# A change to a kernel

A Trainium2 kernel in raw Bass. Each change is traced through the code before it is run; then its result is given, and at the end why.

## The inputs

From the reference program:

~~~python
D_MODEL = 1024
BATCH = 1
SEQ = 256
DEPTH = 2
N_A = DEPTH // 2
N_B = DEPTH - N_A
D_FF = 2816
LRU_WIDTH = D_MODEL
LRU_BLOCKS = 4
LRU_BW = LRU_WIDTH // LRU_BLOCKS
CONV_W = 4
LRU_C = 8.0
N_HEADS = 16
HEAD_DIM = 64
D_ATTN = N_HEADS * HEAD_DIM
Q_BLOCK = 128
EPS = 1e-6
GRID_W = 64
CTX_LEN = 256
FOUR_GROUPS = 4
FOUR_GC = D_MODEL // 8
FOUR_WIDTH = FOUR_GROUPS * FOUR_GC
NA_HEADS = 8
NA_HEAD_DIM = D_MODEL // 16
NA_WIDTH = NA_HEADS * NA_HEAD_DIM
NA_WIN_ROWS = 8
NA_WIN_COLS = 16
POOL_SIZES = (2, 4, 8, 16)
POOL_GC = D_MODEL // len(POOL_SIZES)
MLP_HIDDEN = 4 * D_MODEL
N_MOD = 6
RMS_EPS = 1e-6
N_EVEN = (DEPTH + 1) // 2
N_ODD = DEPTH // 2
_drawn_inputs = setup_inputs
def setup_inputs(seed=0):
    out = dict(first_inputs(seed))
    for name, value in second_inputs(seed + 1).items():
        if name != "x":
            out[name + "_2"] = value
    return out
def setup_inputs(seed=0):
    import zlib
    import numpy as np
    out = dict(_drawn_inputs(seed))
    spreads = {}
    factors = {'ffn1_norm': 8.0,
     'mix_norm': 4.568,
     'a_b_r': 8.0,
     'a_b_i': 8.0,
     'kv_norm': 5.112,
     'k_norm': 8.0,
     'q_norm': 8.0,
     'ffn2_norm': 8.0,
     'norm1_g_2': 7.466,
     'norm2_g_2': 14.7,
     'q_norm_g_2': 24.853,
     'k_norm_g_2': 8.0,
     'rpb_2': 64.0,
     'pool_scale_2': 28.168}
    for name, (base, spread) in spreads.items():
        noise = np.random.default_rng([zlib.crc32(name.encode()), seed]).standard_normal(out[name].shape)
        drawn = base * np.exp(spread * noise) if base else spread * noise
        out[name] = __import__('jax').numpy.asarray(drawn.astype(out[name].dtype))
    for name, factor in factors.items():
        out[name] = (out[name] * factor).astype(out[name].dtype)
    return out
~~~

## The kernel

This version passes the check below. Parts that the changes do not touch are left out, as marked.

~~~python
from contextlib import ExitStack
import numpy as np
from concourse import bass, mybir
F32 = mybir.dt.float32
F32R = mybir.dt.float32r
ALU = mybir.AluOpType
ACT = mybir.ActivationFunctionType
AX_X = mybir.AxisListType.X
P = 128
D = 1024
T = 256
NC = D // P
FF = 2816
FFS = FF // P
MLP = 4096
MLS = MLP // P // 2
CONV = 4
HD = 64
EPS = 1e-6
NMOD = 6
BIG = -1e30
UNIT = 1024
RING = 8
AHEAD = 6
LAG = 2
GROUPS = [(0, 0), (0, 1), (0, 4), (0, 5), (0, 2), (0, 3), (0, 6), (0, 7), (0, 8), (0, 9), (0, 10), (0, 11)]
GROUPS += [(1, _n) for _n in range(12)]
HOME = {"ffn0": range(0, 4), "ffn1": range(4, 8), "ffn2": range(8, 13), "ffn3": range(13, 18), "mlp0": range(18, 24),
        "mlp1": range(24, 24)}
# ... lines 30 to 37 stand in the diff
    _lag, _wide = (LAG, 1) if _name[:3] == "ffn" else (1, 2)
    ORDER[_name] = []
    for _j, _m in enumerate(_mods):
        ORDER[_name] += [("up", _j)] * 2 + [("mod", _j)] * _m
# ... lines 42 to 50 left out
AT = {}
_n = 0
for _name, _count in PHASES:
    AT[_name] = _n
    _n += len(ORDER[_name]) if _name in ORDER else _count
UNITS = _n
assert UNITS % RING == 0
def unit_at(name, kind, j):
    return AT[name] + ORDER[name].index((kind, j))
def end_of(name):
    return AT[name] + len(ORDER[name])
MOD_UNIT = {}
for _name, _groups in HOME.items():
    _m = [n for n, (kind, _) in enumerate(ORDER[_name]) if kind == "mod"]
    for _i, _p in enumerate(_m):
        MOD_UNIT[AT[_name] + _p] = (_groups[_i // 4], _i % 4)
# ... lines 67 to 73 stand in the diff
    if _q:
        MOD_BACK[_c] = _c - max(c for c in MOD_UNIT if c < _c)
# ... lines 76 to 78 left out
SMALL = ["ffn1_0", "ffn1_1", "mix_0", "mix_1", "kv", "ffn2_0", "ffn2_1", "n1_0", "n1_1", "n2_0", "n2_1",
         "cw0", "cw1", "cw2", "cw3", "cb", "br", "bi", "lam", "pscale"]
COL = {n: NC * i for i, n in enumerate(SMALL)}
COL["cond"] = NC * len(SMALL)
COL["bmod"] = COL["cond"] + 2 * NC
# ... lines 84 to 91 stand in the diff
TY = {n: NC * i for i, n in enumerate(["cond", "cond2", "negabs", "e", "den", "q", "q2", "poly", "sp4", "nsp4", "relu",
                                       "G1", "Gc", "G2", "H1", "H2", "Gp", "s", "na", "na_rest", "tok", "tok_scale", "s_third", "brh", "bih", "kcol", "kh", "kh1", "kh2", "kh3",
                                       "ky", "ky1", "ky2", "ky3"])}
OPS = {n: i for i, n in enumerate("ffn0 mix0 y ffn1 kv ffn2 mix1 att ffn3 even mixed mlp0 mlp1".split())}
# ... lines 96 to 102 left out
DVE_SUMS = {n: i for i, n in enumerate(n for n in NORMS if n not in PE_SUMS and n not in POOL_SUMS)}
ROOTS = {n: i for i, n in enumerate(n for n in NORMS if n != "ffn2")}
TS = T + 2
KCOL = 300
# ... lines 107 to 113 stand in the diff
I_UNITS = [AT["gates"] + _n for _n in (5, 7)]
STEPS = {"ffn0": 0, "ffn1": FFS, "ffn2": 2 * FFS, "ffn3": 3 * FFS, "mlp0": 4 * FFS, "mlp1": 4 * FFS + MLS}
class Signals:
    def __init__(self, sem):
# ... lines 118 to 128 left out
        self.lo_ready = sem("lo_ready")
# ... lines 130 to 142 left out
        self.up_scaled = sem("up_scaled")
# ... lines 144 to 149 left out
        self.hid_hi_ready = sem("hid_hi_ready")
        self.hid_ready = sem("hid_ready")
# ... lines 152 to 160 stand in the diff
        self.lam_ready = sem("lam_ready")
        self.conv_first = sem("conv_first")
# ... lines 163 to 192 left out
        self.q_turned = sem("q_turned")
        self.q_out = sem("q_out")
# ... lines 195 to 248 left out
def build(nc, stream, x_in, ctx_in, small, consts, late, poolmat, tab, out):
    with ExitStack() as es:
        def sb(name, cols, dt=F32):
            return es.enter_context(nc.sbuf_tensor(name, [P, cols], dt))
# ... lines 253 to 261 left out
        nrm = sb("nrm", 1024)
        prm = sb("prm", NSMALL)
        cst = sb("cst", NCONST)
        mod_t = sb("mod", 2 * NMOD * NC * 2)
# ... lines 266 to 271 stand in the diff
        u_lo = u_lo_t[:, :].rearrange("p (k t) -> p k t", k=NC)
# ... lines 273 to 275 left out
        hid_hif = hid_hi_t[:, :].bitcast(F32).rearrange("p (s t) -> p s t", s=2)
# ... lines 277 to 283 stand in the diff
        mod_acc = [buf[0][:, 0:512], buf[0][:, 512:1024]]
        ctx_acc = [buf[0][:, 1024:1536], buf[0][:, 1536:2048]]
# ... lines 286 to 290 left out
        q_tok = [[buf[0][:, 1024:1536], buf[0][:, 1536:2048]], [buf5[:, 1536:2048], buf[3][:, 1536:2048]]]
# ... lines 292 to 299 stand in the diff
            return t[:, :].rearrange("p (k t) -> p k t", k=k)
        def col(name, k=0, n=1):
            return prm[:, COL[name] + k:COL[name] + k + n]
# ... lines 303 to 308 left out
        def half(b):
# ... lines 310 to 314 left out
        def sem(name):
            return es.enter_context(nc.semaphore(name))
        S = Signals(sem)
# ... lines 318 to 321 left out
        def _(sp):
            sp.dma_start(prm[:, :], small).then_inc(S.params_in, 16)
            def load(pair, src, i=0):
                slot = pair % (RING // 2)
                sp.dma_start(raw[:, 2 * slot * UNIT:2 * (slot + 1) * UNIT], src).then_inc(raw_landed[slot], 16)
            for pair in range(RING // 2):
# ... lines 328 to 331 left out
                if pair == 1:
                    sp.dma_start(cst[:, 0:CC["tri"]], consts[:, 0:CC["tri"]]).then_inc(S.consts_in, 16)
            with sp.Fori(1, UNITS // RING) as i:
                for slot in range(RING // 2):
                    sp.wait_ge(S.lo_ready, RING * i + 2 * slot + 2 - RING)
# ... lines 337 to 339 left out
        def _(pool):
            gp = nc.gpsimd
            def sum_squares(n):
                m = POOL_SUMS[NORMS[n]]
                for b in range(1, 4):
# ... lines 345 to 347 left out
                    a = buf[4][:, half(0)]
# ... lines 349 to 361 stand in the diff
                    pool.wait_ge(S.mixed_lo, 4)
                    pool.dma_start(buf[4][:, 0:TABW], tab[1]).then_inc(tab_in[1], 16)
                if name == "pool":
# ... lines 365 to 370 stand in the diff
        def _(act):
# ... lines 372 to 383 left out
            def pump_to(last):
                while nxt[0] <= min(last, UNITS - 1):
                    split_hi(nxt[0])
                    nxt[0] += 1
# ... lines 388 to 393 left out
            def square(n, src, b):
                if b == 0 and n:
                    act.wait_ge(S.ms_psum, n)
                sc.activation(buf[4][:, half(b)], src[:, half(b)], ACT.Square).then_inc(S.sq_ready, 1)
# ... lines 398 to 422 left out
            def swiglu(name):
                c0, h0 = AT[name], STEPS[name]
                def hidden(j):
                    act.wait_ge(S.up_scaled, h0 + j + 1)
                    sc.activation(sil, t2[:, 0:T], ACT.Silu).then_inc(S.gated, 1)
                    act.wait_ge(S.hid_f32, h0 + j + 1)
# ... lines 429 to 451 left out
            def sqrelu(name):
                c0, h0 = AT[name], STEPS[name]
                assert nxt[0] == c0 + AHEAD + 2
                last = min(end_of(name) + 4, UNITS)
                def hidden(j):
                    act.wait_ge(S.up_scaled, h0 + (3 if j == 1 else j + 1))
# ... lines 458 to 462 left out
                    act.wait_ge(S.hid_f32, h0 + j + 1)
                    if j == 2:
                        act.wait_ge(S.first_down, 1 if name == "mlp0" else 2)
# ... lines 466 to 494 left out
            swiglu("ffn0")
# ... lines 496 to 501 stand in the diff
                    sc.activation(xc[:, k, :], pad[:, k, 0:T], ACT.Identity, bias=col("cb", k), scale=col("cw0", k))\
# ... lines 503 to 518 left out
            def r_tanh(n):
                if n == 0:
                    act.wait_ge(S.ms_psum, NRM["ffn0"] + 1)
# ... lines 522 to 528 left out
            def mult_root(b):
                act.wait_ge(S.lru_m2, b + 1)
                sc.activation(buf[4][:, half(b)], buf[4][:, half(b)], ACT.Sqrt).then_inc(S.lru_sqrt, 1)
            def gelu(b):
                act.wait_ge(S.acc_read, 4 * RD["gate"] + b + 1)
                sc.activation(buf[1][:, half(b)], buf[1][:, half(b)], ACT.Gelu_apprx_tanh).then_inc(S.gelu_done, 1)
# ... lines 535 to 589 left out
            act.wait_ge(S.ms_psum, NRM["ffn1"] + 1)
            for b in range(4):
                act.wait_ge(S.acc_ready, 4 * ACC["k"] + b + 1)
                sc.activation(buf[4][:, half(b)], psum[:, b, :], ACT.Square).then_inc(S.k_sq, 1)
# ... lines 594 to 596 left out
            for b in range(4):
                act.wait_ge(S.k_turned, b + 1)
                sc.activation(buf[1][:, half(b)], psum[:, b, :], ACT.Identity, scale=col("kg")).then_inc(S.k_out, 1)
# ... lines 600 to 620 left out
            def q_channels(h):
                for b in (2 * h, 2 * h + 1):
                    act.wait_ge(S.q_turned, b + 1)
                    sc.activation(buf[0][:, half(b)], psum[:, b, :], ACT.Identity, scale=col("qg")).then_inc(S.q_out, 1)
            sc.preload_act_table_set("natural_log_exp_and_others")
            q_squares(0)
            pump_to(AT["wo"] + 1)
            q_roots(0)
            pump_to(AT["wo"] + 3)
            q_channels(0)
            def decay_terms(g):
                act.wait_ge(S.z_masked, g + 1)
                if g >= 3:
# ... lines 634 to 672 left out
            act.wait_ge(S.ms_psum, NRM["ffn3"] + 1)
            for j in range(4):
                act.wait_ge(S.acc_ready, 4 * ACC["k2"] + j + 1)
                sc.activation(buf[4][:, half(j)], psum[:, 4 + j, :], ACT.Square).then_inc(S.k2_sq, 1)
# ... lines 677 to 680 left out
            for m in range(4):
                act.wait_ge(S.k2_turned, m + 1)
                sc.activation(buf[1][:, half(m)], psum[:, 4 + m, :], ACT.Identity, scale=col("kg2")).then_inc(S.k2_out, 1)
            pump_to(AT["v2"] + 2)
            for tt in range(2):
                act.wait_ge(S.acc_ready, 4 * ACC["fq2"] + tt + 1)
                sc.activation(buf[4][:, half(tt)], psum[:, tt, :], ACT.Copy).then_inc(S.f_out, 1)
# ... lines 688 to 704 left out
            for b in range(2):
                act.wait_ge(S.acc_read, 4 * RD["fq2"] + 2 * b + 2)
                sc.activation(buf[0][:, half(b)], buf[0][:, half(2 + b)], ACT.Square).then_inc(S.q2_sq, 1)
# ... lines 708 to 723 left out
            for b in range(2):
                sc.activation(buf[0][:, half(2 + b)], psum[:, 4 + b, :], ACT.Identity, scale=col("qg2")).then_inc(S.q2_out, 1)
# ... lines 726 to 731 left out
            def na_turn(i):
# ... lines 733 to 736 left out
                dst = pt[hh].rearrange("p (k q) -> p k q", k=4)[:, :, qt * P:(qt + 1) * P]
                sc.activation(dst, psum[:, 6, :].rearrange("p (k q) -> p k q", k=4), ACT.Copy).then_inc(S.na_tout, 1)
# ... lines 739 to 743 left out
            for kt in range(2):
                act.wait_ge(S.acc_ready, 4 * ACC["v2"] + kt + 1)
                sc.activation(buf[3][:, half(kt)], psum[:, kt, :], ACT.Copy).then_inc(S.v2_out, 1)
# ... lines 747 to 761 left out
            pump_to(AT["mlp0"] + AHEAD + 1)
# ... lines 763 to 769 stand in the diff
                    act.wait_ge(S.x_turned, 2 * h + qt + 1)
                    sc.activation(buf[4][:, half(2 * h + qt)], psum[:, 4 + 2 * h + qt, :], ACT.Square,
# ... lines 772 to 799 left out
            for b in range(4):
                act.wait_ge(S.acc_read, 4 * RD["mlp1"] + b + 1)
                act.dma_start(out[:, half(b)], x_t[:, half(b)]).then_inc(S.out_done, 16)
        @block.vector
        def _(dve):
# ... lines 805 to 807 left out
            def link(ins):
                chain[0] += 1
                ins.then_inc(S.dve_chain, 1)
                dve.wait_ge(S.dve_chain, chain[0])
            def split_lo(c):
# ... lines 813 to 817 left out
                ve.tensor_tensor(w_lo[:, u], raw[:, u], w_hi[:, u].bitcast(F32), ALU.subtract).then_inc(S.lo_ready, 1)
# ... lines 819 to 827 left out
            def modulate(c, g, q):
# ... lines 829 to 831 left out
                if q == 0 and MOD_FREE[g]:
                    dve.wait_ge(S.mod_summed, MOD_FREE[g])
# ... lines 834 to 840 stand in the diff
                if q:
                    dve.wait_ge(S.lo_ready, c - MOD_BACK[c] + 1)
                mac_done(accumulate(acc, w[0], 2 * q, 0))
# ... lines 844 to 852 left out
                ins.then_inc(S.lo_ready, 1)
            def pump_to(last):
                while nxt[0] <= min(last, UNITS - 1):
                    split_lo(nxt[0])
                    nxt[0] += 1
# ... lines 858 to 945 left out
            def swiglu(name):
                c0, h0 = AT[name], STEPS[name]
                def hidden(j):
                    dve.wait_ge(S.up_ready, h0 + j + 1)
                    ve.tensor_tensor(t2.rearrange("p (k t) -> p k t", k=2), bank2(UP_BANK[j]), over2(rstd[:, :]),
                                     ALU.mult).then_inc(S.up_scaled, 1)
                    dve.wait_ge(S.gated, h0 + j + 1)
                    ve.tensor_tensor(h32[:, 0:T], sil, t2[:, T:2 * T], ALU.mult).then_inc(S.hid_f32, 1)
                    dve.wait_ge(S.hid_hi_ready, h0 + j + 1)
                    ve.tensor_tensor(ff_lo[:, j % 4, :], h32[:, 0:T], ff_hif[:, j % 4, :], ALU.subtract)\
                      .then_inc(S.hid_ready, 1)
# ... lines 957 to 969 stand in the diff
                cx = ck(buf[3])
# ... lines 971 to 973 left out
                if k:
# ... lines 975 to 996 stand in the diff
                c0, h0 = AT[name], STEPS[name]
                assert nxt[0] == c0 + AHEAD + 2
                last = min(end_of(name) + 4, UNITS)
                def scaled(j, dst, shift, bank):
                    dve.wait_ge(S.up_ready, h0 + j + 1)
                    ve.tensor_copy(ty(shift, n=2).unsqueeze(2), psum[:, bank:bank + 2, T:T + 1])
                    ve.tensor_tensor(dst.rearrange("p (k t) -> p k t", k=2), psum[:, bank:bank + 2, 0:T],
                                     over2(rstd[:, :]), ALU.mult).then_inc(S.up_scaled, 1)
                def hidden(j):
                    par = j % 2
                    t = third if j == 2 else t2
                    if j == 2:
                        dve.wait_ge(S.hid_ready, h0 + 2)
                    else:
                        scaled(j, t2, "s", 4 + 2 * par)
                    dve.wait_ge(S.relu_done, h0 - STEPS["mlp0"] + j + 1)
                    ve.tensor_tensor(h32, t, t, ALU.mult).then_inc(S.hid_f32, 1)
                    dve.wait_ge(S.hid_hi_ready, h0 + j + 1)
                    ve.tensor_tensor(hid_lo[:, par, :], h32, hid_hif[:, par, :], ALU.subtract).then_inc(S.hid_ready, 1)
                for j in range(MLS):
                    hidden(j)
                    if j == 0:
                        scaled(2, third, "s_third", 2)
                        pump_to(c0 + RING)
                    elif j == 1:
                        pump_to(c0 + 5 + RING)
                    else:
# ... lines 1024 to 1031 stand in the diff
                    ve.tensor_scalar(ck(buf[1])[:, k, :], buf[0][:, 1024 + (k // 2) * T:1024 + (k // 2 + 1) * T], part(1, 0, k),
                                     None, ALU.mult)
# ... lines 1034 to 1047 left out
                add_squares("start", b)
            pump_to(7)
# ... lines 1050 to 1056 stand in the diff
            pump_to(AT["rec"] + 7 + 3)
            pump_to(AT["gates"] + 6)
# ... lines 1059 to 1142 left out
            pump_to(AT["ffn1"] + AHEAD - 1)
            update_and_operand("wout", "ffn1", "ffn2_0", 1.0)
            pump_to(AT["ffn1"] + 7)
# ... lines 1146 to 1154 stand in the diff
            ve.scalar_tensor_tensor(ty("Gc", n=NC), part(0, 1, c=1), 1.0, col("n1_0", n=NC), ALU.add, ALU.mult)\
              .then_inc(S.kv_scale, 1)
            gain_operand_lo("ffn2", "ffn1_1")
# ... lines 1158 to 1165 left out
            for b in range(4):
                dve.wait_ge(S.k_sq, b + 1)
                ve.tensor_reduce(ty("kh", 8 * b, 8), by_heads(buf[4][:, half(b)]), mybir.AxisListType.X, ALU.add).then_inc(S.k_sum, 1)
            dve.wait_ge(S.k_sum, 4)
            for tt in range(2):
                h = ty("kh", 16 * tt, 16)
                ve.tensor_scalar(h, h, 1.0 / HD, ty("kcol", 2 + tt), ALU.mult, ALU.add).then_inc(S.k_ms, 1)
# ... lines 1173 to 1176 left out
            for b in range(4):
                ve.tensor_tensor(by_heads(buf[0][:, half(b)]), by_heads(psum[:, b, :]),
                                 ty("ky", 8 * b, 8).unsqueeze(2).broadcast_to([P, 8, HD]), ALU.mult).then_inc(S.acc_read, 1)
            pump_to(AT["ffn2"] + AHEAD - 1)
            for b in range(4):
                acc_ready("v", b)
                ve.tensor_scalar(buf[2][:, half(b)], psum[:, 4 + b, :], ty("kcol", b // 2), None, ALU.mult).then_inc(S.acc_read, 1)
# ... lines 1184 to 1195 left out
            dve.wait_ge(S.ms_psum, NRM["ffn2"] + 1)
# ... lines 1197 to 1202 left out
            def q_means(h):
                dve.wait_ge(S.q_sum, 2 * h + 2)
                for tt in range(2):
                    t = ty("kh", 16 * h + 8 * tt, 8)
                    ve.tensor_scalar(t, t, 1.0 / HD, ty("kcol", 2 + tt), ALU.mult, ALU.add).then_inc(S.q_ms, 1)
# ... lines 1208 to 1272 left out
            pump_to(AT["ffn3"] + AHEAD - 1)
            update_and_operand("wo", "ffn3", "ffn2_1", 1.0)
            pump_to(AT["ffn3"] + 7)
# ... lines 1276 to 1282 stand in the diff
            scale_gain("G2", 0, 4, "n2_0")
            scale_gain("H1", 1, 1, "n1_1")
            link(ve.tensor_tensor(ty("Gp", n=NC), part(1, 2), col("pscale", n=NC), ALU.mult))
            pump_to(AT["f2"] + 3)
            pump_to(AT["q2"] + 1)
            for j in range(4):
                dve.wait_ge(S.k2_sq, j + 1)
                ve.tensor_reduce(ty("kh", 8 * j, 8), by_heads(buf[4][:, half(j)]), mybir.AxisListType.X, ALU.add).then_inc(S.k2_sum, 1)
            dve.wait_ge(S.k2_sum, 4)
            ve.tensor_scalar(ty("kh", n=32), ty("kh", n=32), 1.0 / HD, EPS, ALU.mult, ALU.add).then_inc(S.k2_ms, 1)
# ... lines 1293 to 1296 left out
            for j in range(4):
                ve.tensor_tensor(by_heads(buf[4][:, half(j)]), by_heads(psum[:, 4 + j, :]),
                                 ty("ky", 8 * j, 8).unsqueeze(2).broadcast_to([P, 8, HD]), ALU.mult).then_inc(S.acc_read, 1)
# ... lines 1300 to 1309 left out
            for b in range(2):
                acc_ready("fq2", 2 + b)
                ve.tensor_copy(buf[0][:, half(2 + b)], psum[:, 2 + b, :]).then_inc(S.acc_read, 2)
# ... lines 1313 to 1321 left out
            for tt in range(2):
                dve.wait_ge(S.q2_sq, tt + 1)
                ve.tensor_reduce(ty("kh", 8 * tt, 8), by_heads(buf[0][:, half(tt)]), mybir.AxisListType.X, ALU.add).then_inc(S.q2_sum, 1)
            dve.wait_ge(S.q2_sum, 2)
            ve.tensor_scalar(ty("kh", n=16), ty("kh", n=16), 1.0 / HD, EPS, ALU.mult, ALU.add).then_inc(S.q2_ms, 1)
# ... lines 1327 to 1332 left out
            for tt in range(2):
                q = by_heads(buf[0][:, half(2 + tt)])
                ve.tensor_tensor(q, q, ty("ky", 8 * tt, 8).unsqueeze(2).broadcast_to([P, 8, HD]), ALU.mult).then_inc(S.q2_scaled, 1)
# ... lines 1336 to 1343 left out
            def na_scores(i):
# ... lines 1345 to 1350 left out
                at = (h % 4) * 6 * HD + (2 - 2 * qt) * HD
# ... lines 1352 to 1367 left out
            for kt in range(2, 4):
                acc_ready("v2", kt)
                ve.tensor_copy(buf[3][:, half(kt)], psum[:, kt, :]).then_inc(S.acc_read, 2)
# ... lines 1371 to 1384 left out
            for b in range(5):
                if b < 4:
                    update_x("woe", lambda k: part(0, 2, k), [b])
                if b:
                    mlp_operand("mlp0", "G2", b - 1)
                    add_squares("woe", b - 1)
# ... lines 1391 to 1397 stand in the diff
            tok, tok_scale = ty("tok", n=8), ty("tok_scale", n=2)
            dve.wait_ge(S.tok_sq, 4)
            link(ve.tensor_tensor(tok[:, 4:6], tok[:, 0:4:2], tok[:, 1:4:2], ALU.add))
# ... lines 1401 to 1437 left out
            mlp_operand("mlp1", "H2", 3)
            for b in range(4):
                add_squares("pool", b)
# ... lines 1441 to 1446 stand in the diff
            te = nc.tensor
            def unit_ready(c, i=0):
                pe.wait_ge(S.lo_ready, RING * i + c + 1)
# ... lines 1450 to 1472 left out
            def product(dst, c, at, hi, lo, first, last, begins=None):
                w = slice((c % RING) * UNIT + at, (c % RING) * UNIT + at + P)
                ins = te.matmul(dst, w_hi[:, w], hi, start=first, stop=False, skip_group_check=True)
                done = int(begun[0] != c) if begins is None else begins
                if done:
                    ins.then_inc(S.unit_used, done)
# ... lines 1479 to 1487 left out
            def by_chunk(c, op, dsts, done, w=T, shared=True, between=None):
                unit_ready(c + len(dsts) - 1)
                for k in range(NC):
                    operand(op, k)
                    for s in range(len(dsts)):
# ... lines 1493 to 1495 left out
                        if k == NC - 1 and s % 2:
                            ins.then_inc(done, 1)
# ... lines 1498 to 1516 left out
            def diagonal_block(c, n, b0, t0, done, begins=None):
                if n % 2 == 0:
                    unit_ready(c)
                for kk in range(2):
                    for mo in range(2):
                        k = 2 * n + kk
                        ins = product(bank2(b0 + n)[:, mo, :], c, ((n % 2) * 4 + kk * 2 + mo) * P,
# ... lines 1524 to 1553 stand in the diff
                first = [bank2(UP_BANK[j])[:, n, :] for j in range(2) for n in range(2)]
                if name == "ffn0":
                    by_chunk(c0, name, first[:1], S.up_ready)
                    all_k(c0 + 1, 0, first[1]).then_inc(S.up_ready, 1)
# ... lines 1558 to 1565 left out
                down(0, 0, unit_at(name, "down", 0), first=True)
                down(1, 1, unit_at(name, "down", 1))
# ... lines 1568 to 1586 stand in the diff
                def up_pair(j):
# ... lines 1588 to 1595 stand in the diff
                    c, par = unit_at(name, "down", j), j % 2
                    pe.wait_ge(S.hid_ready, h0 + j + 1)
# ... lines 1598 to 1602 left out
                def third_read(b):
                    if b == 2:
                        pe.wait_ge(S.up_scaled, h0 + 2)
                pe.wait_ge(S.shift_lo, 1 if name == "mlp0" else 2)
                by_chunk(c0, name, [psum[:, 4 + n, 0:TS] for n in range(3)], S.up_ready, TS, False, between)
                norm_sum(norm)
                all_k(c0 + 3, 0, psum[:, 7, 0:TS], w=TS).then_inc(S.up_ready, 1)
# ... lines 1610 to 1612 left out
                down(1)
# ... lines 1614 to 1628 stand in the diff
                    ins = product(bank2(4 + n // 2)[:, n % 2, :], GATE_UNITS[k], n * P, u_hi[:, k, 0:T], u_lo[:, k, 0:T],
                                  k == 0 and n % 2 == 0, k == NC - 1, begins=done * (n == 0))
# ... lines 1631 to 1684 left out
            def scale_columns():
                pe.wait_ge(S.kv_scale, 1)
                for m, src in enumerate((rstd[:, 0:P], rstd[:, P:T], ms[:, 0:P], ms[:, P:T])):
                    ins = te.matmul(psum[:, 7, KCOL + 2 * m:KCOL + 2 * m + 2], src, ident[:, 0:2], start=m == 0, stop=True,
                                    skip_group_check=True)
                ins.then_inc(S.k_cols, 1)
            def turn_keys():
                for b in range(4):
                    read("k", 2 if b < 2 else 3)
                    for m in range(4):
                        chunk, tt = 2 * b + m // 2, m % 2
                        ins = te.transpose(psum[:, b, m * P:(m + 1) * P], buf[0][:, tt * D + chunk * P:tt * D + (chunk + 1) * P],
                                           ident)
# ... lines 1698 to 1704 stand in the diff
            def q_unit(u, kks=(0, 1)):
                h, c = u // 4, AT["q"] + u
                unit_ready(c)
# ... lines 1708 to 1725 left out
            pe.wait_ge(S.ms_ready, NRM["ffn2"] + 1)
# ... lines 1727 to 1747 left out
            def sums_after(g):
# ... lines 1749 to 1756 left out
                te.matmul(psum[:, 5, 0:T].rearrange("p (h c) -> p h c", h=2), tri, s[:, :, T:STICK], start=True, stop=True,
                          skip_group_check=True).then_inc(S.cum_ready, 1)
# ... lines 1759 to 1802 left out
            for tt in range(2):
                for k in range(NC):
                    at = ((AT["k2"] + k // 2) % RING) * UNIT + (k % 2) * 512
                    w, t, dst = slice(at, at + 512), slice(T + tt * P, T + (tt + 1) * P), psum[:, 4 + tt, :]
                    te.matmul(dst, u_hi[:, k, t], w_hi[:, w], start=k == 0, stop=False)
                    te.matmul(dst, u_hi[:, k, t], w_lo[:, w], start=False, stop=False)
                    ins = te.matmul(dst, u_lo[:, k, t], w_hi[:, w], start=False, stop=k == NC - 1)
# ... lines 1810 to 1816 stand in the diff
                    ins = token_product(psum[:, 6 + tt, :], AT["k2"] + k // 2, (k % 2) * 512, k, tt, k == 0, k == NC - 1)
                    if k == NC - 1:
                        ins.then_inc(S.acc_ready, 1)
            def turn_keys2():
                read("k2", 3)
                for m in range(4):
                    for j in range(4):
                        at = (j + 2) % 4 * P
                        ins = te.transpose(psum[:, 4 + m, at:at + P], buf[4][:, j * 512 + m * P:j * 512 + (m + 1) * P], ident)
                    ins.then_inc(S.k2_turned, 1)
            def turn_queries2():
                pe.wait_ge(S.q2_scaled, 2)
                pe.wait_ge(S.dft1_out, 4)
                for b in range(2):
                    for m in range(4):
                        chunk, tt = 2 * b + m // 2, m % 2
                        at = 1024 + tt * 512 + chunk * P
# ... lines 1834 to 1836 left out
            def token_dft(g):
# ... lines 1838 to 1843 left out
                for qt in range(2):
                    at = qt * 512
# ... lines 1846 to 1876 left out
            pe.wait_ge(S.ms_ready, NRM["ffn3"] + 1)
# ... lines 1878 to 1978 left out
            for b in range(4):
                read("mlp0", b)
                for qt in range(2):
                    for kk in range(2):
                        at = (2 * (b % 2) + kk) * P
# ... lines 1984 to 2008 left out
def weight_stream(w):
# ... lines 2010 to 2012 left out
    def n_out(m):
        return m.reshape(NC, P, -1, P).transpose(2, 1, 0, 3).reshape(-1, P, D)
    def blocks(m):
# ... lines 2016 to 2022 stand in the diff
        for j in range(FFS):
            c = unit_at(name, "up", j)
# ... lines 2025 to 2055 left out
def small_params(w):
    prm = np.zeros((P, NSMALL), np.float32)
# ... lines 2058 to 2071 left out
def shape_constants():
    p = np.arange(P)
    cst = np.zeros((P, NCONST), np.float32)
# ... lines 2075 to 2085 stand in the diff
    c = np.arange(64)
    start = np.clip(c - 8, 0, 48)
    window = (c[None, :] >= start[:, None]) & (c[None, :] < start[:, None] + 16)
    cst[:, CC["colmask"]:CC["colmask"] + HD] = np.tile(np.where(window, 0.0, BIG), (2, 1))
# ... lines 2090 to 2105 left out
def bias_windows(rpb):
# ... lines 2107 to 2109 left out
    for c in range(64):
        at = 64 + 15 - c
# ... lines 2112 to 2115 left out
def kernel(**inputs):
# ... lines 2117 to 2121 left out
    cst, late, poolmat = shape_constants()
# ... lines 2123 to 2133 left out
~~~

## The check

Each version is built for the chip and then run in the instruction-level simulator with its race detector on. The run must end, and the outputs must be finite and agree with the reference within bounds. A version can fail by a data race, a semaphore race, a deadlock, NaN or inf, wrong values, a read of memory that it has not written, or a refusal by the build. The simulator fills memory that was never written with NaN and refuses most reads of bytes that still belong to an earlier tile. The race detector takes semaphore waits and drains, with what follows from them, as order. Queue order serves between TensorE's matmuls and transposes, except in the row-tile case below; on another engine it does not order a compute instruction's write after an earlier compute instruction's read, whatever the distance. It also counts as data races, when nothing orders them, two engines on one PSUM bank and 32-partition quadrant, reads included; two matmuls from different row tiles of one tiling mode into one bank and quadrant; and two Pool instructions in which different Q7 cores both read or both write the same 16 partitions, the cores being counted from each operand's start partition. A wait on an engine's compute instruction covers its earlier compute instructions. Most reads of SBUF or PSUM bytes last written under another tensor's name are refused, padding included.

## Change 1, to the kernel above

~~~diff
--- before.py
+++ after.py
@@ -30,8 +30,6 @@
 CTX_GROUPS = [[0, 1], [4, 5]]
 MODS_AT = {"ffn0": [0] * 6 + [1] * 16, "ffn1": [0] * 6 + [1] * 16, "ffn2": [0] * 6 + [2] * 4 + [1] * 12,
            "ffn3": [0] * 6 + [2] * 4 + [1] * 12, "mlp0": [0] * 3 + [2] * 12 + [0], "mlp1": [0] * MLS}
-SUM_AT = {"ffn0": [8, 12, 16, 20], "ffn1": [8, 12, 16, 20], "ffn2": [6, 8, 12, 16, 20], "ffn3": [6, 8, 12, 16, 20],
-          "mlp0": [3, 5, 7, 9, 11, 13], "mlp1": []}
 ORDER = {}
 for _name, _mods in MODS_AT.items():
     assert sum(_mods) == 4 * len(HOME[_name])
@@ -67,7 +65,7 @@
 MOD_ACC, MOD_FREE = {}, {}
 for _name, _groups in HOME.items():
     for _i, _g in enumerate(_groups):
-        MOD_ACC[_g] = _i % 2 if _name == "mlp0" else int(_i >= len(_groups) - 3)
+        MOD_ACC[_g] = _g % 2
         MOD_FREE[_g] = max([g + 1 for g in range(_g) if MOD_ACC[g] == MOD_ACC[_g]], default=0)
 MOD_BACK = {}
 for _c, (_g, _q) in MOD_UNIT.items():
@@ -84,8 +82,8 @@
 COL["kg"] = COL["bmod"] + 2 * NMOD * NC
 COL["qg"], COL["qg2"], COL["kg2"] = COL["kg"] + 1, COL["kg"] + 2, COL["kg"] + 3
 NSMALL = COL["kg"] + 4
-CC = {"ident": 0, "ones": 128, "tri": 256, "headsum": 384, "stick": 512, "colmask": 896, "headbc": 960}
-NCONST = CC["headbc"] + NC * P
+CC = {"ident": 0, "ones": 128, "tri": 256, "stick": 384, "colmask": 768}
+NCONST = CC["colmask"] + HD
 NLATE = 1024 + 2 * P
 STICK = T + P
 TABW = 4 * 6 * HD
@@ -107,7 +105,6 @@
 CTX_FROM = 10
 ATT_PUMP = [AT["wo"] + 4, AT["wo"] + 6] + [AT["ffn3"] + _g for _g in range(6)]
 UP_BANK = [4, 5, 7, 6] + [4 + _j % 2 for _j in range(4, FFS)]
-MOD_COL = 300
 NA_PUMP = [AT["woe"] + _n for _n in (4, 5, 6, 7, 8, 9, 9, 10)]
 GATE_UNITS = [AT["gates"] + _n for _n in (0, 1, 2, 4, 8, 9, 10, 11)]
 R_UNITS = [AT["gates"] + _n for _n in (3, 6)]
@@ -152,9 +149,10 @@
         self.cond_silu = sem("cond_silu")
         self.mod_mac = sem("mod_mac")
         self.mod_summed = sem("mod_summed")
-        self.mod_read = sem("mod_read")
+        self.mod_in = sem("mod_in")
+        self.mod_biased = sem("mod_biased")
         self.ctx_summed = sem("ctx_summed")
-        self.ctx_read = sem("ctx_read")
+        self.ctx_mod_in = sem("ctx_mod_in")
         self.dve_chain = sem("dve_chain")
         self.lam_abs = sem("lam_abs")
         self.lam_exp = sem("lam_exp")
@@ -266,6 +264,7 @@
         tiny = sb("tiny", NC * len(TY))
         buf = [sb(f"buf{n}", 2048) for n in range(5)]
         buf5 = sb("buf5", NC * (T + CONV - 1))
+        mod_row = sb("mod_row", 512)
         psum = es.enter_context(nc.psum_tensor("psum", [P, 8, 512], F32))
         x = x_t[:, :].rearrange("p (k t) -> p k t", k=NC)
         u_hi = u_hi_t[:, :].rearrange("p (k t) -> p k t", k=NC)
@@ -277,7 +276,7 @@
         ff_hi = hid_hi_t[:, :].rearrange("p (s t) -> p s t", s=4)
         ff_lo = hid_lo_t[:, :].rearrange("p (s t) -> p s t", s=4)
         ff_hif = hid_hi_t[:, :].bitcast(F32).rearrange("p (s t) -> p s t", s=4)
-        mod = mod_t[:, :].rearrange("p (l j c) -> p l j c", l=2, c=2)
+        mod = mod_t[:, :].rearrange("p (l c j) -> p l j c", l=2, c=2)
         pad = buf5[:, :].rearrange("p (k t) -> p k t", k=NC)
         t2, sil, h32 = buf5[:, 0:512], buf5[:, 512:768], buf5[:, 768:1280]
         third = buf[4][:, 0:512]
@@ -292,8 +291,6 @@
         eps_ms = buf[4][:, 1536:1792]
         na_slots = [buf5[:, 0:512], buf5[:, 512:1024], nrm[:, 0:512], nrm[:, 512:1024]]
         ident, ones, tri = (cst[:, CC[n]:CC[n] + P] for n in ("ident", "ones", "tri"))
-        headsum = cst[:, CC["headsum"]:CC["headsum"] + P].rearrange("p (k h) -> p k h", k=NC)
-        headbc = cst[0:16, CC["headbc"]:CC["headbc"] + NC * P].rearrange("p (k n) -> p k n", k=NC)
         stick = cst[:, CC["stick"]:CC["stick"] + STICK]
         colmask = cst[:, CC["colmask"]:CC["colmask"] + HD]
         def ck(t, k=NC):
@@ -349,13 +346,35 @@
                     gp.tensor_tensor(a, a, buf[4][:, half(b)], ALU.add).then_inc(S.pool_sum, 1)
                 pool.wait_ge(S.pool_sum, 3 * m + 3)
                 gp.tensor_tensor(buf[4][:, 0:T], buf[4][:, 0:T], buf[4][:, T:2 * T], ALU.add).then_inc(S.ctx_ssq, 1)
+            def group_sum(acc, done, count, dst, landed, landings):
+                gp.partition_all_reduce(mod_row[:, :], acc, P, bass.bass_isa.ReduceOp.add).then_inc(done, 1)
+                pool.wait_ge(done, count)
+                pool.dma_start(dst, mod_row[0:1, :].rearrange("o (p m) -> o p m", m=4)).then_inc(landed, 16)
+                pool.wait_ge(landed, 16 * landings)
+            def last_unit(g):
+                return max(c for c, (group, _) in MOD_UNIT.items() if group == g)
+            def sum_groups(name):
+                for g in HOME[name]:
+                    l, at = GROUPS[g][0], 4 * GROUPS[g][1]
+                    pool.wait_ge(S.lo_ready, last_unit(g) + 1)
+                    group_sum(mod_acc[MOD_ACC[g]], S.mod_summed, g + 1, mod[:, l, at:at + 4, 0], S.mod_in, g + 1)
+                    for f in range(2):
+                        if g == CTX_GROUPS[f][-1]:
+                            for n in range(2):
+                                at = 4 * GROUPS[CTX_GROUPS[f][n]][1]
+                                group_sum(ctx_acc[n], S.ctx_summed, 2 * f + n + 1, mod[:, 0, at:at + 4, 1], S.ctx_mod_in, 2 * f + n + 1)
             pool.wait_ge(S.hi_ready, 4)
             pool.dma_start(cst[:, CC["tri"]:], consts[:, CC["tri"]:]).then_inc(S.mixer_consts_in, 16)
             for n, name in enumerate(NORMS):
+                if name == "ffn0":
+                    sum_groups("ffn0")
                 if name == "ctx":
                     pool.wait_ge(S.acc_ready, 4 * ACC["wout"] + 4)
                     pool.dma_start(buf[3][:, :], ctx_in).then_inc(S.ctx_in, 16)
+                    sum_groups("ffn1")
                 if name == "woe":
+                    sum_groups("ffn2")
+                    sum_groups("ffn3")
                     pool.wait_ge(S.acc_ready, 4 * ACC["ffn3"] + 4)
                     pool.dma_start(buf5[:, 0:NLATE], late).then_inc(S.late_in, 16)
                     pool.dma_start(buf[2][:, 0:TABW], tab[0]).then_inc(tab_in[0], 16)
@@ -365,6 +384,7 @@
                     pool.wait_ge(S.na_max, 16)
                     pool.dma_start(buf[2][:, :], poolmat[:, 0:8 * T]).then_inc(S.poolmat_in, 16)
                     pool.dma_start(buf[0][:, 1024:2048], poolmat[:, 8 * T:]).then_inc(S.poolsum_in, 16)
+                    sum_groups("mlp0")
                 if name in POOL_SUMS:
                     sum_squares(n)
         @block.scalar
@@ -496,6 +516,8 @@
             gain_operand("mix_0", "ffn0", early=AT["rec"] + AHEAD)
             pump_to(AT["gates"] + 6)
             xc = ck(buf[0])
+            act.wait_ge(S.mod_summed, HOME["ffn0"][-1] + 1)
+            act.wait_ge(S.ctx_summed, 2)
             for b in range(4):
                 act.wait_ge(S.acc_read, 4 * RD["rec"] + b + 1)
                 for k in (2 * b, 2 * b + 1):
@@ -763,7 +785,7 @@
             root("woe")
             sqrelu("mlp0")
             sc.preload_act_table_set("sqrt_and_others")
-            act.wait_ge(S.mod_read, HOME["mlp0"][-1] + 1)
+            act.wait_ge(S.mod_biased, 1)
             shift_operand(1)
             for h in range(2):
                 for qt in range(2):
@@ -834,7 +856,7 @@
                 f = 0 if g in CTX_GROUPS[0] else 1
                 ctx = g in CTX_GROUPS[f]
                 if ctx and q == 0 and f == 1:
-                    dve.wait_ge(S.ctx_summed, 1)
+                    dve.wait_ge(S.ctx_summed, 2)
                 n = CTX_GROUPS[f].index(g) if ctx else None
                 acc = mod_acc[MOD_ACC[g]]
                 w = [raw[:, (c % RING) * UNIT + kk * 512:(c % RING) * UNIT + (kk + 1) * 512] for kk in range(2)]
@@ -957,13 +979,9 @@
                 for j in range(FFS - 2):
                     hidden(j)
                     pump_to(c0 + RING + j if j < 2 else unit_at(name, "down", j) - 1)
-                    if j in SUM_AT[name]:
-                        read_modulation(HOME[name][SUM_AT[name].index(j)])
                     if name == "ffn2" and CTX_FROM <= j <= CTX_FROM + NC:
                         context_operand(j - CTX_FROM)
                 hidden(FFS - 2)
-                pump_to(end_of(name) - 1)
-                read_modulation(HOME[name][-1])
                 pump_to(end_of(name) + 3)
                 hidden(FFS - 1)
             def context_operand(k):
@@ -975,22 +993,11 @@
                     dve.wait_ge(S.ctx_hi, k)
                     ve.scalar_tensor_tensor(u_lo[:, k - 1, T:2 * T], cx[:, k - 1, :], part(0, 0, k - 1, 1),
                                             u_hif[:, k - 1, T:2 * T], ALU.add, ALU.subtract).then_inc(S.ctx_lo, 1)
-            def read_modulation(g, bank=6, at0=0):
-                l, at = GROUPS[g][0], 4 * GROUPS[g][1]
-                dve.wait_ge(S.mod_summed, g + 1)
-                ve.tensor_tensor(mod[:, l, at:at + 4, 0], psum[:, bank, at0:at0 + 8].rearrange("p (m t) -> p m t", t=2)[:, :, 0],
-                                 prm[:, COL["bmod"] + 48 * l + at:COL["bmod"] + 48 * l + at + 4], ALU.add)\
-                  .then_inc(S.mod_read, 1)
-            def read_context_modulation(f):
-                dve.wait_ge(S.ctx_summed, f + 1)
-                for n, g in enumerate(CTX_GROUPS[f]):
-                    at = 4 * GROUPS[g][1]
-                    ins = ve.tensor_tensor(mod[:, 0, at:at + 4, 1],
-                                           psum[:, 6, 8 + 8 * n:16 + 8 * n].rearrange("p (m t) -> p m t", t=2)[:, :, 0],
-                                           prm[:, COL["bmod"] + at:COL["bmod"] + at + 4], ALU.add)
-                ins.then_inc(S.ctx_read, 1)
-            def modulation_done(name):
-                dve.wait_ge(S.mod_read, HOME[name][-1] + 1)
+            def add_bias(l, at, end, c=0):
+                link(ve.tensor_tensor(mod[:, l, at:end, c], mod[:, l, at:end, c],
+                                      prm[:, COL["bmod"] + 48 * l + at:COL["bmod"] + 48 * l + end], ALU.add))
+            def modulation_in(last):
+                dve.wait_ge(S.mod_in, 16 * (last + 1))
             def scale_gain(dst, l, n, gain, c=0):
                 link(ve.scalar_tensor_tensor(ty(dst, n=NC), part(l, n, c=c), 1.0, col(gain, n=NC), ALU.add, ALU.mult))
             def sqrelu(name):
@@ -1024,8 +1031,6 @@
                         pump_to(min(unit_at(name, "up", j + 1) + 1 + RING, last - 1) if j + 1 < MLS else last - 1)
                     if name == "mlp0" and j == 2:
                         pooled_shift()
-                    if j in SUM_AT[name]:
-                        read_modulation(HOME[name][SUM_AT[name].index(j)], 4 + 2 * (j % 2), MOD_COL)
             def pooled_shift():
                 dve.wait_ge(S.poolsum_in, 16)
                 for k in range(NC):
@@ -1050,7 +1055,6 @@
             rms("start")
             swiglu("ffn0")
             update_and_operand("ffn0", "mix0", "mix_0", 0.5)
-            read_context_modulation(0)
             link(ve.memset(pad[:, :, 0:CONV - 1], 0.0))
             pump_to(AT["rec"] + AHEAD - 1)
             rms("ffn0")
@@ -1146,9 +1150,10 @@
             rms("wout")
             swiglu("ffn1")
             update_and_operand("ffn1", "kv", "kv", 0.5, T)
-            read_context_modulation(1)
-            modulation_done("ffn1")
-            dve.wait_ge(S.ctx_read, 2)
+            modulation_in(HOME["ffn1"][-1])
+            dve.wait_ge(S.ctx_mod_in, 16 * 4)
+            add_bias(0, 0, 32)
+            add_bias(0, 0, 16, 1)
             pump_to(AT["k"] + AHEAD - 1)
             rms("ffn1")
             scale_gain("G1", 0, 1, "n1_0", 0)
@@ -1276,7 +1281,9 @@
             rms("wo")
             swiglu("ffn3")
             update_x("ffn3", 0.5)
-            modulation_done("ffn3")
+            modulation_in(HOME["ffn3"][-1])
+            add_bias(0, 32, 48)
+            add_bias(1, 0, 24)
             pump_to(AT["k2"] + AHEAD - 1)
             rms("ffn3")
             normed_operand("even", lambda k: ty("G1", k), lambda k: part(0, 0, k))
@@ -1391,7 +1398,9 @@
             pump_to(AT["mlp0"] + AHEAD + 1)
             rms("woe")
             sqrelu("mlp0")
-            modulation_done("mlp0")
+            modulation_in(HOME["mlp0"][3])
+            add_bias(1, 24, 40)
+            dve.sem_inc(S.mod_biased, 1)
             scale_gain("H2", 1, 4, "n2_1")
             update_x("mlp0", lambda k: part(0, 5, k))
             shift_operand(1)
@@ -1441,6 +1450,8 @@
             pump_to(AT["mlp1"] + AHEAD + 1)
             rms("pool")
             sqrelu("mlp1")
+            modulation_in(HOME["mlp0"][-1])
+            add_bias(1, 40, 48)
             update_x("mlp1", lambda k: part(1, 5, k))
         @block.tensor
         def _(pe):
@@ -1524,30 +1535,13 @@
                                       u_hi[:, k, t0:t0 + T], u_lo[:, k, t0:t0 + T], kk == 0 and mo == 0, kk == 1,
                                       begins=None if begins is None else begins * (kk == 0 and mo == 0))
                 ins.then_inc(done, 1)
-            def last_unit(g):
-                return max(c for c, (group, _) in MOD_UNIT.items() if group == g)
-            def sum_modulation(g, acc, c, i=0, bank=6, at=0):
-                unit_ready(c, i)
-                if not isinstance(g, int) or g:
-                    pe.wait_ge(S.mod_read, g)
-                for m in range(4):
-                    ins = te.matmul(psum[:, bank, at + 2 * m:at + 2 * m + 2], mod_acc[acc][:, m * P:(m + 1) * P],
-                                    ones[:, 0:2], start=m == 0, stop=True, skip_group_check=True)
-                ins.then_inc(S.mod_summed, 1)
-            def sum_context(f):
-                unit_ready(last_unit(CTX_GROUPS[f][1]))
-                pe.wait_ge(S.mod_read, HOME[f"ffn{f}"][-1] + 1)
-                for m in range(8):
-                    ins = te.matmul(psum[:, 6, 8 + 2 * m:10 + 2 * m], ctx_acc[m // 4][:, (m % 4) * P:(m % 4 + 1) * P],
-                                    ones[:, 0:2], start=m == 0, stop=True, skip_group_check=True)
-                ins.then_inc(S.ctx_summed, 1)
             def up(c, i, j, bank, h0):
                 if not isinstance(j, int) or j > 2:
                     pe.wait_ge(S.up_scaled, h0 + j - 1)
                 all_k(c, i, bank2(bank)[:, 0, :])
                 all_k(c + 1, i, bank2(bank)[:, 1, :]).then_inc(S.up_ready, 1)
             def swiglu(name, norm, free=lambda: None):
-                c0, h0, groups = AT[name], STEPS[name], HOME[name]
+                c0, h0 = AT[name], STEPS[name]
                 def down(j, slot, c, i=0, first=False, last=False):
                     pe.wait_ge(S.hid_ready, h0 + j + 1)
                     one_k(c, i, ff_hi[:, slot, :], ff_lo[:, slot, :], 0, first, last)
@@ -1568,19 +1562,12 @@
                 for j in range(4, 10):
                     up(unit_at(name, "up", j), 0, j, UP_BANK[j], h0)
                     down(j - 2, (j - 2) % 4, unit_at(name, "down", j - 2))
-                    if j in SUM_AT[name]:
-                        g = groups[SUM_AT[name].index(j)]
-                        sum_modulation(g, 0, last_unit(g))
                 with pe.Fori(0, (FFS - 10) // 4) as i:
                     for s in range(4):
                         j, c = 10 + 4 * i + s, unit_at(name, "up", 10 + s)
                         up(c, 2 * i, j, 4 + s % 2, h0)
                         down(j - 2, s, c + 3, 2 * i)
-                        if s == 2:
-                            sum_modulation(groups[-3] + i, 1, unit_at(name, "mod", 13), 2 * i)
                 down(FFS - 2, (FFS - 2) % 4, end_of(name) - 2)
-                if name in ("ffn0", "ffn1"):
-                    sum_context(int(name[3]))
                 down(FFS - 1, (FFS - 1) % 4, end_of(name) - 1, last=True)
             def sqrelu(name, norm, between=None):
                 c0, h0 = AT[name], STEPS[name]
@@ -1588,8 +1575,6 @@
                     c, bank = unit_at(name, "up", j), 4 + 2 * (j % 2) if j != 2 else 2
                     if j > 2:
                         pe.wait_ge(S.up_scaled, h0 + max(j - 1, 3))
-                    if j - 2 in SUM_AT[name]:
-                        pe.wait_ge(S.mod_read, HOME[name][SUM_AT[name].index(j - 2)] + 1)
                     all_k(c, 0, psum[:, bank, 0:TS], w=TS)
                     all_k(c + 1, 0, psum[:, bank + 1, 0:TS], w=TS).then_inc(S.up_ready, 1)
                 def down(j, first=False, last=False):
@@ -1614,15 +1599,10 @@
                 for j in range(3, MLS):
                     up_pair(j)
                     down(j - 1)
-                    if j in SUM_AT[name]:
-                        g = HOME[name][SUM_AT[name].index(j)]
-                        pe.wait_ge(S.up_scaled, h0 + j + 1)
-                        sum_modulation(g, MOD_ACC[g], last_unit(g), bank=4 + 2 * (j % 2), at=MOD_COL)
                 down(MLS - 1, last=True)
             swiglu("ffn0", "start")
             project("rec", "mix0", 0, lambda b: read("ffn0", b), hooks={1: lambda: norm_sum("ffn0")})
             pe.wait_ge(S.ms_ready, NRM["ffn0"] + 1)
-            pe.wait_ge(S.ctx_read, 1)
             def gate_chunk(k, done):
                 unit_ready(GATE_UNITS[k])
                 for n in range(NC):
@@ -1698,7 +1678,6 @@
                     ins.then_inc(S.k_turned, 1)
             project_tokens("k", 0, lambda b: read("ffn1", b), {2: lambda: norm_sum("ffn1"), 5: scale_columns})
             pe.wait_ge(S.k_cols_read, 1)
-            pe.wait_ge(S.ctx_read, 2)
             project_tokens("v", 4, lambda b: None, {4: turn_keys})
             read("v", 1)
             swiglu("ffn2", "ctx", lambda: read("v", 3))
@@ -1810,7 +1789,6 @@
                     if tt == 0 and k == 3:
                         norm_sum("ffn3")
                 ins.then_inc(S.acc_ready, 1)
-            pe.wait_ge(S.mod_read, HOME["ffn3"][-1] + 1)
             for k in range(NC):
                 operand("even", k)
                 for tt in range(2):
@@ -2016,7 +1994,7 @@
         return m.reshape(2, 2, 2, P, 2, P).transpose(0, 3, 1, 2, 4, 5).reshape(2, P, UNIT)
     def halves(m):
         return m.reshape(4, 2, P, 512).transpose(0, 2, 1, 3).reshape(4, P, UNIT)
-    mods = w["w_mod_2"].reshape(2, 4, 2, P, 12, 512).transpose(0, 4, 1, 3, 2, 5).reshape(-1, P, UNIT)
+    mods = w["w_mod_2"].reshape(2, 4, 2, P, 12, 4, P).transpose(0, 4, 1, 3, 2, 6, 5).reshape(-1, P, UNIT)
     for f, (w13, w2) in enumerate([("ffn1_w13", "ffn1_w2"), ("ffn2_w13", "ffn2_w2")] * 2):
         l, name = f // 2, f"ffn{f}"
         u13, u2 = n_out(w[w13][l]), k_in(w[w2][l])
@@ -2075,11 +2053,6 @@
     cst[:, CC["ident"]:CC["ident"] + P] = np.eye(P)
     cst[:, CC["ones"]:CC["ones"] + P] = 1.0
     cst[:, CC["tri"]:CC["tri"] + P] = p[:, None] >= p[None, :]
-    for m in range(NC):
-        for half in range(2):
-            h = 2 * m + half
-            cst[HD * half:HD * (half + 1), CC["headsum"] + 16 * m + h] = 1.0
-            cst[h, CC["headbc"] + P * m + HD * half:CC["headbc"] + P * m + HD * (half + 1)] = 1.0
     diagonal = np.where(p[:, None] < p[None, :], 0.0, BIG)
     cst[:, CC["stick"]:CC["stick"] + P] = diagonal
     cst[:, CC["stick"] + T:CC["stick"] + STICK] = diagonal
~~~

### Trace

1. Hunks in order.
- `SUM_AT` goes. `MOD_ACC[_g]` becomes `_g % 2`, which feeds `MOD_FREE`.
- The constants lose `headsum` and `headbc`; `MOD_COL` goes.
- Semaphores: `mod_read` and `ctx_read` go; `mod_in`, `mod_biased` and `ctx_mod_in` come.
- A new `mod_row` has 512 columns. `mod` becomes (l c j). The headsum and headbc views go.
- Pool gains `group_sum` and `sum_groups`, called at NORMS "ffn0", "ctx", "woe" (ffn2 and ffn3) and "pool" (mlp0).
- ACT waits on `mod_summed` and `ctx_summed` before the convolution, and on `mod_biased` before `shift_operand(1)`.
- DVE: the context restart waits for 2; the PSUM reads become `add_bias` and `modulation_in`.
- PE: all the ones-matmuls for the modulation, and the waits with them, go.
- Host: the columns of `w_mod_2` are permuted; the constants shrink.

2. Permutation. The reshaped axes are (l, 4, kk, P, 12, m, p), and the transpose gives l, 12, 4, P, kk, p, m. A 512-column unit half is thus indexed p*4+m. `mod_row[0:1, :].rearrange("o (p m) -> o p m", m=4)` sends element (p, m) to `mod[:, l, at:at + 4, 0]`, partition p, column m. Chunk at+m of channel p agrees with the `bmod` layout. The destination steps partitions in dim 0, as the Trainium skill's DMA rules want. The source has a leading 1 and the same 512 elements; whether the builder insists on equal rank is not shown.

3. Space and memories. `mod_row` adds 2048 bytes per partition, and the constants lose 128+1024 columns, 4608 bytes. The sum shrinks. Pool reads `buf[0]` and writes `mod_row`, both SBUF, so its lack of a PSUM port is not touched.

4. Is `mod_row` reused too early? The reduce increments `done`, Pool waits `done >= count`, issues the DMA, then waits `landed >= 16 * landings`. For g=0 the counts are 1 and 16, for g=5 they are 6 and 96, for g=23 they are 24 and 384. Only one DMA is in flight on each semaphore, and the next reduce follows its full count. This is ordered in both directions.

5. Are the accumulators reused too early within a phase? `MOD_FREE[g]` is the last group of equal parity plus one: g=2 waits for 1, g=12 for 11, g=23 for 22. DVE waits at q == 0. Context: g=1 yields `ctx_summed` 1, 2; g=5 yields 3, 4; the f == 1 restart waits for 2. `last_unit` with `lo_ready` covers the final accumulate of each group. Closed inside the phases.

6. Can Pool be late enough to deadlock? At "ctx" it waits for `acc_ready` of wout, before ffn1; group 6 needs mod_summed 5, which Pool delivers in `sum_groups("ffn1")`. In ffn2, group 10 needs 9, from the call at "woe". Pool reaches it after the ctx squares, unless a name between ctx and woe is in POOL_SUMS. That dictionary is left out; the final increment in `sum_squares`, `ctx_ssq`, fits ctx alone.

7. Column ranges. Groups 0-7 are layer 0, chunks 0-31, with `add_bias(0, 0, 32)`. Groups 4, 5 map to 2, 3, so context fills 0-15, with `add_bias(0, 0, 16, 1)`. Groups 8-17 fill (0, 32-47) and (1, 0-23). `HOME["mlp0"][3]` is 21, so 18-21 fill (1, 24-39); 22, 23 fill (1, 40-47), biased before the last `update_x`. Pool's later DMA into 40-47 is disjoint from the bias add on 24-39. `mod_biased` follows a linked add. All agree.

8. What follows each phase in `buf[0]`? `mod_acc` is `buf[0][:, 0:512]` and `buf[0][:, 512:1024]`. Formerly PE read them, and DVE's `read_modulation(HOME[name][-1])` before the end of each swiglu ordered everything after. Now each phase needs its own wait.
- ffn0: the next printed writer is ACT's `xc = ck(buf[0])`, preceded by `mod_summed >= 4` and `ctx_summed >= 2`. Good.
- ffn1: the next printed writer is DVE's key scaling into `buf[0][:, half(b)]`, preceded by `modulation_in(7)` and `ctx_mod_in >= 64`. Good.
- ffn3: `modulation_in(17)` precedes what DVE does next in `buf[0]`. Good.

9. ffn2 has no such line. Its groups are 8 to 12. DVE's last wait there is for group 12, `MOD_FREE[12]` = 11, which covers sums through g=10. The sums of g=11 (`buf[0]` columns 512-1023) and g=12 (columns 0-511) are waited for by nobody at the end of the swiglu. The next wait on `mod_summed` is for group 13, value 12, in ffn3; the next on `mod_in` is after ffn3.

10. Who writes those columns between? ACT's `q_channels(0)`: for b in (0, 1) it waits `S.q_turned >= b + 1` and then writes `buf[0][:, half(b)]` from PSUM; `half(0)` and `half(1)` are columns 0-511 and 512-1023. `q_turned` comes from PE, whose transposes depend on the q projection and DVE's scaling. None of those printed depends on Pool's reduce. The call precedes the decay terms and ffn3, so group 13's wait comes later.

11. Does another path order the read first? Pool's reduce of g=12 waits for `lo_ready`, which orders it after DVE's accumulate, not before ACT's write. Pool signals only `mod_summed` and `mod_in` there; the late and table DMAs come after. `mod_read` in an unprinted line would no longer exist, so no old wait survives in hidden code under that name. The partition-wide reduce is also slow: the Trainium skill's GPSIMD page measures a partition-axis `tensor_reduce` of [128, 2048] at about 248 µs, so a backlog of groups 11 and 12 is plausible. The read and the overwrite stay unordered.

12. Remaining places. After mlp0, groups 22 and 23 are waited for only after mlp1; whether columns 0-1023 of `buf[0]` are rewritten in between stands partly in omitted lines. The removed PE waits on `mod_read` and `ctx_read` guarded bank 6, which the modulation no longer uses, so they can go.

13. Weighing. The shape question of step 2 and the POOL_SUMS question of step 6 are only possible. The missing order between Pool's reads of `mod_acc` for groups 11 and 12 and ACT's `q_channels(0)` writes holds on every schedule by the printed waits. The likely report is a data race on `buf[0]` after ffn2; if the queries land first in fact, the modulation values would be wrong too.

Verdict before the run: it fails with a data race (chance of passing: 12 in 100).

### Result

The version failed with a data race.

~~~text
RaceCondition: Single-core race (core 0)
WRITE(buf0) without proper synchronization with prior op READ(buf0) which is Pool instruction #46, but this WRITE is only synchronized with Pool instructions through #42.
Prior Instruction I-201 :  PL PartitionAllReduce wait:S[lo_ready]>=291 out=[dt.float32@mod_row_set:[[512, 128], [1, 512]]] in=[dt.float32@buf0_set:[[2048, 128], [1, 512]]] isa_opcode=240 verify=True op_name=PartitionAllReduce _channels=128 _reduce_op=ReduceOp.add  update:S[mod_summed]++1
Current Instruction I-1552 : ACT Activation wait:S[q_turned]>=1 out=[dt.float32@buf0_set:[[2048, 128], [1, 512]]] in=[dt.float32@psum_set:[[4096, 128], [1, 512]], 0, dt.float32@prm_set+273:[[276, 128], [1, 1]], 0] func=ActivationFunctionType.Identity  update:S[q_out]++1
~~~

## Trying a fix

Steps 9 to 11 found it. I-201 is Pool's reduce #46 reading `buf[0]` columns 0-511; I-1552 is `q_channels(0)` waiting only for `q_turned>=1`, ordered through #42. `mod_summed` must reach 13 before that call. After mlp0, groups 22 and 23 likely need the same wait.

~~~diff
--- before.py
+++ after.py
@@ -650,4 +650,5 @@
             q_roots(0)
             pump_to(AT["wo"] + 3)
+            act.wait_ge(S.mod_summed, HOME["ffn2"][-1] + 1)
             q_channels(0)
             def decay_terms(g):
@@ -1399,5 +1400,5 @@
             rms("woe")
             sqrelu("mlp0")
-            modulation_in(HOME["mlp0"][3])
+            modulation_in(HOME["mlp0"][-1])
             add_bias(1, 24, 40)
             dve.sem_inc(S.mod_biased, 1)
~~~

The value 13 covers the reduces of groups 11 and 12 before ACT writes columns 0-1023. Pool needs only units of ffn2 for them, so no cycle appears. After mlp0, the count of 384 covers groups 22 and 23, whose units DVE has already split. No space is added. The remaining risk is a later fault that this race hid, perhaps in left-out lines on `buf[0]` or `mod`. Chance of passing: 77 in 100.

The patched version passed the check.

The pass confirms that both waits can be met and that no further fault shows in the check; the patched version was not run on a chip. The wait for 13 cures the fault. The mlp0 wait rests on a guess at left-out lines, is not tested alone, and likely orders more than needed: it gives up the overlap of the sums of groups 22 and 23 with the work up to the last `add_bias`.

"Pool needs only units of ffn2 for them" is false: `sum_groups("ffn2")` also stands behind Pool's earlier waits, such as the one for `acc_ready` of wout.

## Why change 1 failed

The deciding rule is the check's: only waits and drains, with what follows from them, order a write after another engine's read. The Trainium skill's architecture overview also calls unsynchronised access by two engines a real hazard. Before the change, PE read these columns, so ACT's wait on `q_turned`, which PE signals later, covered those reads; `read_modulation(HOME[name][-1])` near the end of every `swiglu` also ordered them before DVE's later work. With the reads on Pool, `q_turned` no longer covers them. On a chip a late Pool would sum query data into the modulation; not run.

The trace in hindsight. The verdict before the run was right, by the real cause. Steps 9 and 10 decided it, and they hold. Step 10 took `half(0)` and `half(1)` as columns 0-511 and 512-1023, though the body of `half` is left out; the message bears out `half(0)`: it prints a 512-column operand with no offset added, where it prints `prm_set+273` for `qg`. It does not show `half(1)`. The pass of the patched version settles the rank doubt of step 2 and the deadlock doubt of step 6. It does not settle whether groups 22 and 23 in step 12 needed a wait, since the patch adds one. Step 11's backlog estimate remains not run.

To carry over. When a reduction moves to another engine and its per-phase read-back is removed, list for each phase the next writer of the accumulator's bytes, under any alias, and find a wait that covers the last group's read, not only the group that reuses the slot.
